# A change to a kernel

A Trainium2 kernel in raw Bass. Each change is traced through the code before it is run; then its result is given, and at the end why.

## The inputs

From the reference program:

~~~python
D_MODEL = 2048
BATCH = 1
SEQ = 256
DEPTH = 1
DIFF_HEADS = 8
DIFF_D = 64
NSA_HEADS = 8
NSA_KV = 2
NSA_GROUP = NSA_HEADS // NSA_KV
NSA_DK = 128
NSA_DV = 128
CMP_LEN = 32
CMP_STRIDE = 16
CMP_HIDDEN = 256
SLC_LEN = 64
SLC_TOPK = 16
WINDOW = 512
N_BUCKETS = 32
MAX_DISTANCE = 128
D_FF = 5632
CONV_W = 3
Q_BLOCK = 128
EPS = 1e-6
NEG = -1e30
FORCE = 1e30
TINY = 1e-30
DIFF_QK = DIFF_HEADS * 2 * DIFF_D
DIFF_V = DIFF_HEADS * 2 * DIFF_D
NSA_Q = NSA_HEADS * NSA_DK
NSA_K = NSA_KV * NSA_DK
NSA_V = NSA_KV * NSA_DV
N_GATES = NSA_HEADS * 3
SPLIT_SIZES = (DIFF_QK, DIFF_QK, DIFF_V, NSA_Q, NSA_K, NSA_V, NSA_K, NSA_V, NSA_K, NSA_V, N_GATES)
IN_COLS = 2 * DIFF_QK + DIFF_V + NSA_Q + 3 * (NSA_K + NSA_V) + N_GATES
MIX_WIDTH = DIFF_HEADS * 2 * DIFF_D + NSA_HEADS * NSA_DV
ATTN_WIDTH = D_MODEL // 2
HEAD_DIM = 64
N_Q_HEADS = ATTN_WIDTH // HEAD_DIM
N_KV_HEADS = 2
GROUP = N_Q_HEADS // N_KV_HEADS
KV_WIDTH = N_KV_HEADS * HEAD_DIM
WINDOW_2 = 128
BLOCK = 128
def setup_inputs(seed=0):
    out = dict(first_inputs(seed))
    for name, value in second_inputs(seed + 1).items():
        if name != "x":
            out[name + "_2"] = value
    return out
def setup_inputs(seed=0):
    import zlib
    import numpy as np
    out = dict(_drawn_inputs(seed))
    spreads = {}
    factors = {'lambda_q2': 8.0,
     'cmp_pos_k': 8.0,
     'conv_b': 5.884,
     'rnn_lb_logits_2': 8.0,
     'rnn_norm_gain_2': 3.908}
    for name, (base, spread) in spreads.items():
        noise = np.random.default_rng([zlib.crc32(name.encode()), seed]).standard_normal(out[name].shape)
        drawn = base * np.exp(spread * noise) if base else spread * noise
        out[name] = __import__('jax').numpy.asarray(drawn.astype(out[name].dtype))
    for name, factor in factors.items():
        out[name] = (out[name] * factor).astype(out[name].dtype)
    return out
~~~

## The kernel

This version passes the check below. Parts that the changes do not touch are left out, as marked.

~~~python
import math
import numpy as np
import concourse.bass as bass
from concourse import mybir
from contextlib import ExitStack
F32 = mybir.dt.float32
F32R = mybir.dt.float32r
ALU = mybir.AluOpType
ACT = mybir.ActivationFunctionType
AX = mybir.AxisListType
P = 128
D = 2048
S = 256
# ... lines 14 to 23 left out
CMP_LEN, CMP_STRIDE, HID = 32, 16, 256
# ... lines 25 to 49 left out
def plan():
    out, n, acc, up = {}, 0, 0, 0
    order = [("in1", "tok", 12, 8), ("cmp", "raw", 1, 16), ("out1", "tok", 4, 8),
             ("up1a", "feat", 12, FT), ("down1a", "tok", 4, 12), ("up1b", "feat", 10, FT), ("down1b", "tok", 4, 10),
             ("in2", "tok", 11, 8), ("out2", "tok", 4, 8),
             ("up2a", "feat", 8, FT), ("down2a", "tok", 4, 16), ("up2b", "feat", 8, FT), ("down2b", "tok", 4, 16)]
    for name, kind, blocks, tiles in order:
        out[name] = Gemm(kind, n, blocks, tiles, up if kind == "feat" else acc, int(name in ("up1b", "down1b", "up2b", "down2b")))
# ... lines 58 to 69 left out
def shape_constants():
    i = np.arange(P)
    c = {}
    c["ident"] = np.eye(P, dtype=np.float32)
# ... lines 74 to 109 left out
def build(nc, w, out, scratch, roots):
# ... lines 111 to 113 left out
    def ev(name):
        if name not in sems:
            sems[name] = ctx.enter_context(nc.semaphore(name))
        return sems[name]
    with ctx:
# ... lines 119 to 124 left out
        ident = sb("ident", [P, P])
        grow = sb("grow", [P, D])
        cols = sb("cols", [P, 96])
        posT = sb("posT", [P, 2, CMP_LEN])
        convT = sb("convT", [P, 4, 2 * F1 // P])
# ... lines 130 to 145 left out
        part = sb("part", [P, 2, HID], F32, mixer1)
# ... lines 147 to 152 left out
        hankel = grow[:, :].rearrange("p (h j) -> p h j", h=8)
# ... lines 154 to 159 left out
        blocks = grow[:, :].rearrange("p (v l g c) -> p v l g c", v=2, l=CMP_LEN, g=NKV)
# ... lines 161 to 201 left out
        lowsum = grow[:, 0:4 * S].rearrange("p (a s) -> p a s", a=4)
        post = grow[:, 4 * S:8 * S].rearrange("p (a s) -> p a s", a=4)
        PS = ctx.enter_context(nc.psum_tensor("PS", [P, 8, 512], F32))
# ... lines 205 to 228 left out
        WT = {"in1": (w["w_in"][0], 0), "out1": (w["w_out"][0], 0),
              "down1a": (w["w_down"][0], 0), "down1b": (w["w_down"][0], 24),
              "in2": (w["w_in_2"][0], 0), "out2": (w["w_out_2"][0], 0),
# ... lines 232 to 234 left out
        PAIRS = {"in1": 5, "out1": 2, "down1a": 2, "down1b": 0, "in2": 5, "out2": 2, "down2a": 2, "down2b": 2}
# ... lines 236 to 240 left out
        def tok_order(eng, name, tile, take, before, defer, extra, ahead, beside=None):
# ... lines 242 to 282 left out
        def _(sp):
# ... lines 284 to 286 left out
            def tok_block(name, i, b, base):
                m, k0 = WT[name]
                col, _, _, wd = place(name, i, b)
# ... lines 290 to 316 left out
            tok("out1")
# ... lines 318 to 320 left out
            tok("down1b")
            tok("in2")
            tok("out2")
# ... lines 324 to 333 left out
        def _(pool):
# ... lines 335 to 386 left out
            pool.dma_start(grow[:, :], w["post_mix_norm"][0:1, :].broadcast_to((P, D))).then_inc(ev("grow_in"), 16)
# ... lines 388 to 392 left out
            pool.dma_start(grow[:, :], w["post_ffn_norm"][0:1, :].broadcast_to((P, D))).then_inc(ev("grow_in"), 16)
            inv_sqrt(5, small[:, 4:6], small[:, 2:4], 2)
            pool.wait_ge(ev("resid"), 4 * TT)
            pool.dma_start(grow[:, :], w["mix_post_gain_2"][0:1, :].broadcast_to((P, D))).then_inc(ev("grow_in"), 16)
# ... lines 397 to 407 left out
            pool.dma_start(grow[:, :], w["mlp_post_gain_2"][0:1, :].broadcast_to((P, D))).then_inc(ev("grow_in"), 16)
# ... lines 409 to 412 left out
        NORMED = {"out1": 0, "down1b": 1, "out2": 2, "down2b": 3}
# ... lines 414 to 416 left out
        def _(act):
# ... lines 418 to 424 left out
            def tok(name, dst, before=None, defer=False, then_first=None, beside=None):
# ... lines 426 to 434 left out
                def take(i, b):
                    col, nb, bank, wd = place(name, i, b)
# ... lines 437 to 443 left out
                    if name in NORMED:
                        for t in range(TT):
                            src = yacc[:, t, span(col, wd)] if dst == "squares of sums" else PS[:, 2 * bank + t, 0:wd]
                            last = nc.scalar.activation(junk[:, 2 * bank + t, :], src, ACT.Square, accum_out=parts[:, t, span(nb, 1)])
                        last.then_inc(ev("part"), 1)
                        return
                    for t in range(TT):
                        rs = small[:, 4 + t:5 + t] if name == "in2" else 1.0
                        last = nc.scalar.activation(dst[:, t, span(col, wd)], PS[:, 4 * g.turned + 2 * bank + t, 0:wd], ACT.Copy, scale=rs)
# ... lines 453 to 457 left out
                if name not in NORMED:
# ... lines 459 to 477 left out
            def feat(name, conv, before=None, beside=None):
# ... lines 479 to 490 left out
                def first_tap(i):
# ... lines 492 to 494 left out
                    for a in range(4):
                        f = i * 2 + (2 * (g.acc if name == "up1b" else 0) + a % 2 + F1 // P * (a // 2))
                        nc.scalar.activation(post[:, a, :], pre[:, a, 2:2 + S], ACT.Identity,
                                             scale=convT[:, 2, span(f, 1)], bias=convT[:, 3, span(f, 1)])\
# ... lines 499 to 529 left out
                def tail(part):
                    if part == 0:
                        low_sums(g.blocks - 1, 1)
                    if part == 1 and conv:
                        first_tap(g.blocks - 1)
                    if part == 2:
# ... lines 536 to 541 left out
            act.dma_start(ident[:, :], w["ident"]).then_inc(ev("ident_in"), 16)
# ... lines 543 to 561 left out
            def compress(s):
                if s in (4, 8):
                    v = s // 4 - 1
                    act.wait_ge(ev("tile_used"), used(G["cmp"].first + STAGES * (v + 1)))
                    nc.scalar.activation(part[:, v, :], PS[:, 6 + v, 0:HID], ACT.Copy).then_inc(ev("part_out"), 1)
# ... lines 567 to 592 left out
            first_tiles("out1")
# ... lines 594 to 600 left out
            tok("out1", "squares", then_first="up1a")
# ... lines 602 to 605 left out
            tok("down1b", "squares of sums", before=last_up, then_first="in2")
# ... lines 607 to 667 left out
            first_tiles("out2")
# ... lines 669 to 675 left out
            tok("out2", "squares", then_first="up2a")
# ... lines 677 to 682 left out
        def _(dve):
# ... lines 684 to 689 left out
            def tok(name, add, before=None, extra=None, then_first=None, beside=None):
# ... lines 691 to 697 left out
                def take(i, b):
                    col, nb, bank, wd = place(name, i, b)
                    if add:
                        dve.wait_ge(ev("tile_used"), used((nb + 1) * g.tiles + g.first))
                        for t in range(TT):
                            last = nc.vector.tensor_tensor(yacc[:, t, span(col, wd)], PS[:, 4 * g.turned + 2 * bank + t, 0:wd],
                                                           yacc[:, t, span(col, wd)], ALU.add)
                        last.then_inc(ev("acc_free"), 1)
                    dve.wait_ge(ev("grow_in"), 16 * (NORMED[name] + 1))
                    dve.wait_ge(ev("part"), nb + (4 * NORMED[name] + 1))
                    for t in range(TT):
                        src = yacc[:, t, span(col, wd)] if add else PS[:, 2 * bank + t, 0:wd]
                        last = nc.vector.tensor_tensor(yacc[:, t, span(col, wd)], src, grow[:, span(col, wd)], ALU.mult)
                    if not add:
                        last.then_inc(ev("acc_free"), 1)
                tok_order(dve, name, tile, take if name in NORMED else None, before, False, extra,
                          None if then_first is None else lambda: first_tiles(then_first), beside)
            def feat(name, conv, before=None, beside=None):
# ... lines 716 to 732 left out
                def taps(i):
                    for tap, name_ in ((1, "tap_mid"), (0, "conv_done")):
# ... lines 735 to 738 left out
                        for a in range(4):
                            f = i * 2 + (2 * (g.acc if name == "up1b" else 0) + a % 2 + F1 // P * (a // 2))
                            last = nc.vector.scalar_tensor_tensor(post[:, a, :], pre[:, a, tap:tap + S],
                                                                  convT[:, tap, span(f, 1)], post[:, a, :],
# ... lines 743 to 779 left out
                def tail(part):
                    if part == 0:
                        join(g.blocks - 1, 1)
                    if part == 1 and conv:
                        taps(g.blocks - 1)
                    if part == 2:
# ... lines 786 to 791 left out
            def root_of_x(k, n):
# ... lines 793 to 798 left out
                for t in range(TT):
                    nc.vector.tensor_scalar(diag[:, t, :], ident[:, :], small[:, 4 + t:5 + t], None, ALU.mult)\
# ... lines 801 to 812 left out
            def residual(name, n):
                dve.wait_ge(ev("part"), 4 * NORMED[name] + 4)
# ... lines 815 to 837 left out
            nc.vector.tensor_copy(convT[:, :, :], PS[:, 6, :].rearrange("p (j f) -> p j f", j=4)[:, :, 0:88])
# ... lines 839 to 969 left out
            first_tiles("out1")
# ... lines 971 to 977 left out
            tok("out1", False, then_first="up1a")
            residual("out1", 3)
# ... lines 980 to 984 left out
            dve.wait_ge(ev("acc_free"), 2 + G["down1b"].acc)
            tok("down1b", True, before=last_up, then_first="in2")
            residual("down1b", 5)
# ... lines 988 to 1067 left out
            first_tiles("out2")
# ... lines 1069 to 1080 left out
                nc.vector.tensor_tensor(proj2[:, t, C_IR:C_IR + 1024], proj2[:, t, C_FR:C_FR + 1024],
                                        proj2[:, t, C_GR:C_GR + 1024], ALU.mult).then_inc(ev("mixed2"), 1)
            split_turned("mix2")
            tok("out2", False, then_first="up2a")
            residual("out2", 9)
            split_turned("n4")
            last_up = feat("up2a", False, beside=root_beside(5, 10))
            tok("down2a", False, before=last_up)
            last_up = feat("up2b", False, before=nothing)
            dve.wait_ge(ev("acc_free"), 2 + G["down2b"].acc)
            tok("down2b", True, before=last_up)
            residual("down2b", 11)
        @block.tensor
        def _(pe):
            def tok(name, lhs, up=None, turned=None, extra=None):
                g, pairs = G[name], PAIRS[name]
                T = g.tiles
                def one(i, b, base):
                    _, nb, bank, wd = place(name, i, b)
                    pe.wait_ge(ev("acc_free"), nb + (g.acc + 1))
                    for j in range(T):
                        if turned is not None and b == 0:
                            pe.wait_ge(ev("actlo_" + turned), max(4, TC * (j + 1)))
                        if up is not None and b == 0 and j == T - (2 if up.startswith("up2") else 1):
                            pe.wait_ge(ev("g_lo"), 1 + G[up].acc + G[up].blocks)
                        s = (b * T + j) % SPLITS
                        pe.wait_ge(ev("lo_done"), base + (j + 1 + STAGES))
                        for c in range(TC):
                            k = TC * j + c
                            h, l = whi[:, s, c * wd:(c + 1) * wd], wlo[:, s, c * wd:(c + 1) * wd]
                            for t in range(TT):
                                o = PS[:, 4 * g.turned + 2 * bank + t, 0:wd]
                                ah, al = lhs[:, k, t * P:(t + 1) * P], lhs[:, k, S + t * P:S + (t + 1) * P]
                                nc.tensor.matmul(o, ah, h, start=k == 0, stop=False)
                                nc.tensor.matmul(o, ah, l, start=False, stop=False)
                                last = nc.tensor.matmul(o, al, h, start=False, stop=k == TC * T - 1)
                        last.then_inc(ev("tile_used"), 1)
                if up is not None:
                    pe.wait_ge(ev("pre_done"), 1 + G[up].acc + G[up].blocks)
                    pe.wait_ge(ev("g_lo"), G[up].acc + G[up].blocks)
                if pairs:
                    with pe.Fori(0, pairs) as i:
                        for b in range(2):
                            one(i, b, i * (2 * T) + (g.first + b * T))
                for b in range(2 * pairs, g.blocks):
                    if extra is not None:
                        extra(b)
                    one(None, b, g.first + b * T)
            def feat(name, down=None, turned=None):
                g = G[name]
                with pe.Fori(0, g.blocks // 2) as r:
                    for s in range(2):
                        i = r * 2 + s
                        pe.wait_ge(ev("pre_done"), i + (g.acc + 1))
                        if s == 1 and down is not None:
                            pe.wait_ge(ev("acc_free"), 2 + G[down].acc + G[down].blocks)
                        for j in range(FT):
                            if turned is not None and s == 0:
                                pe.wait_ge(ev("actlo_" + turned), min(FC * (j + 1), KC))
                            pe.wait_ge(ev("lo_done"), i * FT + (g.first + j + 1 + STAGES))
                            for c in range(FC):
                                k = j % (FT // 2) * FC + c
                                for f in range(2):
                                    o = PS[:, 4 * (s ^ g.turned) + 2 * (j // (FT // 2)) + f, :]
                                    at = slice(c * FW + f * P, c * FW + (f + 1) * P)
                                    nc.tensor.matmul(o, whi[:, j % SPLITS, at], actT[:, k, :], start=k == 0, stop=False)
                                    last = nc.tensor.matmul(o[:, S:2 * S], wlo[:, j % SPLITS, at], actT[:, k, 0:S],
                                                            start=False, stop=k == KC - 1)
                            last.then_inc(ev("tile_used"), 1)
            def turn(name, ready, n):
                if ready != "resid":
                    pe.wait_ge(ev(ready), n)
                for c in range(KC):
                    if ready == "resid" and c % 8 == 0:
                        pe.wait_ge(ev("resid"), n + (c // 8 + 1) * TT)
                    for t in range(TT):
                        at = (c % 2) * S + t * P
                        if ready == "diag":
                            last = nc.tensor.matmul(PS[:, c // 2, at:at + P], src_of(name, t, c), diag[:, t, :], start=True, stop=True)
                        else:
# ... lines 1161 to 1166 stand in the diff
            pe.wait_ge(ev("ident_in"), 16)
            pe.wait_ge(ev("vecs_in"), 16 * 7)
            pe.wait_ge(ev("more_vecs_in"), 16 * 7)
            nc.tensor.transpose(PS[:, 7, 0:90], vecs[0:90, 0, :], ident[0:90, 0:90])
            nc.tensor.transpose(PS[:, 7, 128:192], vecs[0:64, 1, :], ident[0:64, 0:64])
            for j in range(4):
                last = nc.tensor.transpose(PS[:, 6, j * P:j * P + 88], vecs[0:88, 2 + j, :], ident[0:88, 0:88])
            last.then_inc(ev("vecs_mm"), 1)
            pe.wait_ge(ev("cols"), 1)
            def bias_rows(b):
                k = b - G["in1"].blocks + 2
                if k >= 0:
                    pe.wait_ge(ev("flip_in"), 16)
                    pe.wait_ge(ev("hankel_in"), 16 * (k + 1))
                    pe.wait_ge(ev("actlo_n1"), KC)
                    if k:
                        pe.wait_ge(ev("bias_done"), 4)
                    for n in range(4):
                        nc.tensor.matmul(PS[:, 4 + n, :], flip, hankel[:, 2 * n:2 * n + 2, :].rearrange("p h j -> p (h j)"),
                                         start=True, stop=True).then_inc(ev("bias_mm"), 1)
            turn("n1", "diag", 2)
            tok("in1", actT, turned="n1", extra=bias_rows)
            pe.wait_ge(ev("acc_free"), 2 + G["in1"].blocks)
            pe.wait_ge(ev("bias_done"), 8)
            COLS = ([C_DQ + c * P for c in range(8)] + [C_DK + c * P for c in range(8)] + [C_NQ + c * P for c in range(8)]
                    + [c0 + g * P for c0 in (C_KC, C_VC, C_KS, C_KW) for g in range(NKV)])
            for m, n in enumerate(TURN1):
                if m >= 8:
                    pe.wait_ge(ev("qt_d" if m % 2 else "qt_a"), (m - 8) // 2 + 1)
                for c in range(2):
                    for t in range(TT):
                        at = COLS[2 * n + c]
                        last = nc.tensor.transpose(PS[:, m % 8, c * S + t * P:c * S + (t + 1) * P],
                                                   proj[:, t, at:at + P], ident[:, :])
                last.then_inc(ev("qt_mm"), 1)
            pe.wait_ge(ev("qt_a"), 8)
            pe.wait_ge(ev("qt_d"), 8)
            def hidden():
                pe.wait_ge(ev("part_out"), 2)
                for n in range(4):
                    last = nc.tensor.matmul(PS[:, 6, n * 32:(n + 1) * 32], part[:, n // 2, n % 2 * P:(n % 2 + 1) * P], stack[:, :],
                                            start=True, stop=True)
                last.then_inc(ev("hidden_mm"), 1)
            def compress(s):
                g = G["cmp"]
                if 1 <= s <= g.tiles // 2:
                    pe.wait_ge(ev("tile_used"), used(g.first + 2 * s))
                    pe.sem_inc(ev("lo_done"), 2)
                if s < g.tiles // 2:
                    v = s // 4
                    pe.wait_ge(ev("blocks_done"), 4 * (v + 1) + 1)
                    for j in (2 * s, 2 * s + 1):
                        pe.wait_ge(ev(f"landed{j % STAGES}"), 16 * ((g.first + j) // STAGES + 1))
                        for l in range(FC):
                            k = FC * (j % STAGES) + l
                            last = nc.tensor.matmul(PS[32 * l:32 * l + 32, 6 + v, 0:HID],
                                                    blocks[:, v, k, :, :].rearrange("p g c -> p (g c)"),
                                                    stage[:, j % STAGES, l * HID:(l + 1) * HID],
                                                    start=j % STAGES == 0, stop=j % STAGES == STAGES - 1)
                        last.then_inc(ev("tile_used"), 1)
                if s == 8:
                    pe.wait_ge(ev("stack_in"), 16)
                    hidden()
                    pe.wait_ge(ev("w2_in"), 32)
                    pe.wait_ge(ev("hid_done"), 1)
                    for a in range(2):
                        nc.tensor.matmul(PS[:, 7, 0:32], w2[:, 0, a, :], hid[:, 0, a, :], start=a == 0, stop=a == 1)
                    for g in range(NKV):
                        for a in range(2):
                            last = nc.tensor.matmul(PS[0:NC, 7, (2 + g) * P:(3 + g) * P], hid[:, 1, a, g * 16:g * 16 + NC],
                                                    w2[:, 1, a, :], start=a == 0, stop=a == 1)
                    last.then_inc(ev("kc_mm"), 1)
                if s == 9:
                    pe.wait_ge(ev("kc_out"), 1)
                    for n in range(HN * TT):
                        h, t = n // TT, n % TT
                        g = h // (HN // NKV)
                        last = nc.tensor.matmul(PS[:, 7, n * 16:n * 16 + NC], QT[:, 16 + h, t * P:(t + 1) * P],
                                                kcT[:, g * 16:g * 16 + NC], start=True, stop=True)
                    last.then_inc(ev("cmp_mm"), 1)
                if s == 10:
                    pe.wait_ge(ev("cmp_probs"), 1)
            def branch(s):
                if s < HD:
                    return [(QT[64 * m:64 * m + 64, s, :], QT[64 * m:64 * m + 64, 8 + s, :]) for m in range(2)], C_DV + s * P
                h, kind = (s - HD) // 2, (s - HD) % 2
                g = h // (HN // NKV)
                return [(QT[:, 16 + h, :], QT[:, 28 + 2 * kind + g, :])], (C_VS, C_VW)[kind] + g * P
            for s in range(NBR + 3):
                if s < NBR:
                    if s >= 2:
                        pe.wait_ge(ev("max1"), s - 1)
                    for m, (q, k) in enumerate(branch(s)[0]):
                        nc.tensor.matmul(PS[:, 2 * (s % 2) + m, 0:P], q[:, 0:P], k[:, 0:P], start=True, stop=True)
                        last = nc.tensor.matmul(PS[:, 2 * (s % 2) + m, P:SK], q[:, P:S], k[:, 0:S], start=True, stop=True)
                    last.then_inc(ev("log_mm1"), 1)
                compress(s)
                if 2 <= s < NBR + 2:
                    r = s - 2
                    pe.wait_ge(ev("probs1"), r + 1)
                    if r >= 1:
                        pe.wait_ge(ev("pt_out1"), r if r <= HD else r - 1)
                    src = probs[:, r % 2, :] if r < HD else scores[:, r % 2, 0, :]
                    for b in range(3):
                        last = nc.tensor.transpose(PS[:, bank_of(4, r), b * P:(b + 1) * P], src[:, b * P:(b + 1) * P], ident[:, :])
                    if r >= HD:
                        last = nc.tensor.transpose(PS[0:NC, bank_of(4, r), SK:SK + P], pcs[:, (r - HD) // 2, (r - HD) % 2, :], ident[:, :])
                    last.then_inc(ev("pt_mm1"), 1)
                if s >= 3:
                    r = s - 3
                    pe.wait_ge(ev("pt_out1"), r + 1)
                    if r >= 1:
                        pe.wait_ge(ev("o_out1"), r if r <= HD else r - 1)
                    v = branch(r)[1]
                    pt, o = probsT[:, r % 2, :], PS[:, bank_of(5, r), :]
                    if r >= HD:
                        nc.tensor.matmul(o[:, 2 * P:3 * P], pcT[:, r % 2, :], vc[:, (r - HD) // HN, :], start=True, stop=True)
                    nc.tensor.matmul(o[:, 0:P], pt[:, 0:P], proj[:, 0, v:v + P], start=True, stop=True)
                    nc.tensor.matmul(o[:, P:2 * P], pt[:, P:2 * P], proj[:, 0, v:v + P], start=True, stop=False)
                    nc.tensor.matmul(o[:, P:2 * P], pt[:, 2 * P:3 * P], proj[:, 1, v:v + P], start=False, stop=True)\
                        .then_inc(ev("pv_mm1"), 1)
# ... lines 1288 to 1299 stand in the diff
            pe.wait_ge(ev("kdup"), 1)
            for m, n in enumerate(TURN2):
                if m >= 8:
                    pe.wait_ge(ev("qt2_d" if m % 2 else "qt2_a"), (m - 8) // 2 + 1)
                for c in range(2):
                    for t in range(TT):
                        if n == 4:
                            src = kdup[:, t, c, :, :].rearrange("p u d -> p (u d)")
                        else:
                            at = C_QA + (2 * n + c) * P if n < 4 else C_QR + (2 * n + c - 16) * P
                            src = proj2[:, t, at:at + P]
                        last = nc.tensor.transpose(PS[:, m % 8, c * S + t * P:c * S + (t + 1) * P], src, ident[:, :])
                last.then_inc(ev("qt2_mm"), 1)
            pe.wait_ge(ev("qt2_a"), 7)
            pe.wait_ge(ev("qt2_d"), 6)
            pe.wait_ge(ev("ln_done"), 1)
            pe.wait_ge(ev("f_done"), 1)
            for n in range(4):
                for k in range(4):
                    h, t = 4 * (n % 2) + k, n // 2
                    last = nc.tensor.transpose(PS[:, n, k * P:(k + 1) * P], lnf[:, h, t * P:(t + 1) * P], ident[:, :])
                last.then_inc(ev("logf_mm"), 1)
            pe.wait_ge(ev("logf_out"), 4)
            def window_scores(s):
                if s >= 1:
                    pe.wait_ge(ev("max2"), s)
                rows = slice(64 * (s % 2), 64 * (s % 2) + 64)
                q, k = QT2[rows, s // 2, :], QT2[rows, 8 + s // (HA // NKV), :]
                nc.tensor.matmul(PS[:, 6, 0:P], q[:, 0:P], k[:, 0:P], start=True, stop=True)
                nc.tensor.matmul(PS[:, 6, P:SK], q[:, P:S], k[:, 0:S], start=True, stop=True).then_inc(ev("log_mm2"), 1)
            def window_turn(r):
                pe.wait_ge(ev("exp2"), r + 1)
                if r >= 1:
                    pe.wait_ge(ev("o_out2"), r)
                for b in range(3):
                    last = nc.tensor.transpose(PS[:, 7, b * P:(b + 1) * P], scores2[:, r % 2, b * P:(b + 1) * P], ident[:, :])
                last.then_inc(ev("pt_mm2"), 1)
            def window_values(r):
                pe.wait_ge(ev("pt_out2"), r + 1)
                v = C_VA + r // (HA // NKV) * 64
                pt, o = probsT2[:, r % 2, :], PS[:, 7, SK:SK + P]
                nc.tensor.matmul(o[:, 0:64], pt[:, 0:P], proj2[:, 0, v:v + 64], start=True, stop=True)
                nc.tensor.matmul(o[:, 64:P], pt[:, P:2 * P], proj2[:, 0, v:v + 64], start=True, stop=False)
                nc.tensor.matmul(o[:, 64:P], pt[:, 2 * P:3 * P], proj2[:, 1, v:v + 64], start=False, stop=True)\
                    .then_inc(ev("pv_mm2"), 1)
            NR = HR * TT
            pe.wait_ge(ev("key_done"), 1)
            pe.wait_ge(ev("mix2_in"), 64)
            def exponents(n):
                h, t = n // TT, n % TT
                if n >= 1:
                    pe.wait_ge(ev("fac"), n)
                lf = logf[:, t, h, :]
                nc.tensor.matmul(PS[:, 0, :], lf, sums[:, 0:4, :].rearrange("p l t -> p (l t)"), start=True, stop=True)
                nc.tensor.matmul(PS[:, 1, 0:3 * P], lf, sums[:, 4:7, :].rearrange("p l t -> p (l t)"), start=True, stop=True)
                nc.tensor.matmul(PS[:, 1, 3 * P:4 * P], lf, sums[:, 7 + t, :], start=True, stop=True).then_inc(ev("exps_mm"), 1)
            exponents(0)
            for n in range(NR + 3):
                if 1 <= n <= NR:
                    r = n - 1
                    h, t = r // TT, r % TT
                    pe.wait_ge(ev("qf"), r + 1)
                    pe.wait_ge(ev("kf"), r + 1)
                    if r >= 1:
                        pe.wait_ge(ev("masked"), r)
                    if t == 1:
                        pe.wait_ge(ev("kcross_done"), h + 1)
                        if h >= 1:
                            pe.wait_ge(ev("cross_out"), h)
                        nc.tensor.matmul(PS[:, 4, 0:P], kcross[:, :], qf[:, 7, :], start=True, stop=True).then_inc(ev("cross_mm"), 1)
                    for l in range(8):
                        lhs = kf[:, l, :] if l < 7 else QT2[:, 24 + h, t * P:(t + 1) * P]
                        rhs = qf[:, l, :] if l < 7 else QT2[:, 16 + h, t * P:(t + 1) * P]
                        last = nc.tensor.matmul(PS[:, 2 + l // 4, (l % 4) * P:(l % 4 + 1) * P], lhs, rhs, start=True, stop=True)
                    last.then_inc(ev("att_mm"), 1)
                if n < HA:
                    window_scores(n)
                if n >= 3:
                    r = n - 3
                    h, t = r // TT, r % TT
                    pe.wait_ge(ev("att_out"), r + 1)
                    if r >= 1:
                        pe.wait_ge(ev("o_out"), r)
                    v = C_IR + h * P
                    if t == 0:
                        nc.tensor.matmul(PS[:, 5, 0:P], attT[:, r % 2, :], proj2[:, 0, v:v + P], start=True, stop=True).then_inc(ev("o_mm"), 1)
                    else:
                        nc.tensor.matmul(PS[:, 5, 0:P], attT[:, r % 2, :], proj2[:, 1, v:v + P], start=True, stop=False)
                        pe.wait_ge(ev("cross_out"), h + 1)
                        nc.tensor.matmul(PS[:, 5, 0:P], crossT[:, :], proj2[:, 0, v:v + P], start=False, stop=True).then_inc(ev("o_mm"), 1)
                if 2 <= n < HA + 2:
                    window_turn(n - 2)
                if n + 1 < NR:
                    exponents(n + 1)
                if 2 <= n < HA + 2:
                    window_values(n - 2)
            pe.wait_ge(ev("o_out"), NR)
# ... lines 1397 to 1402 stand in the diff
            tok("down2a", gT2, "up2a")
            feat("up2b", "down2a")
            tok("down2b", gT2, "up2b")
_INS = ["x", "pre_mix_norm", "w_in", "lambda_q1", "lambda_k1", "lambda_q2", "lambda_k2", "diff_subln", "cmp_pos_k",
        "cmp_pos_v", "cmp_k_w1", "cmp_k_w2", "cmp_v_w1", "cmp_v_w2", "rel_bias", "w_out", "post_mix_norm",
        "pre_ffn_norm", "w_up", "conv_w", "conv_b", "w_down", "post_ffn_norm", "w_in_2", "attn_sinks_2",
        "attn_out_gain_2", "rnn_lb_logits_2", "rnn_norm_gain_2", "w_out_2", "mix_pre_gain_2", "mix_post_gain_2",
        "mlp_pre_gain_2", "mlp_post_gain_2", "w_up_2", "w_down_2"]
def kernel(**inputs):
    import concourse.bacc as bacc
    from concourse.bass_utils import run_bass_kernel_spmd
    nc = bacc.Bacc("TRN2", target_bir_lowering=False, num_devices=1)
    arrays, w = {}, {}
    for name in _INS:
        a = np.ascontiguousarray(inputs[name])
        arrays[f"in_{name}"] = a
        w[name] = nc.dram_tensor(f"in_{name}", a.shape, F32, kind="ExternalInput").ap()
    for name, a in shape_constants().items():
        arrays[f"const_{name}"] = a
        w[name] = nc.dram_tensor(f"const_{name}", a.shape, F32, kind="ExternalInput").ap()
    out = nc.dram_tensor("out", (1, S, D), F32, kind="ExternalOutput").ap()
    scratch = nc.dram_tensor("bias_by_distance", (16, SK), F32, kind="Internal").ap()
    roots = nc.dram_tensor("root_rows", (TT, P), F32, kind="Internal").ap()
    build(nc, w, out, scratch, roots)
    r = run_bass_kernel_spmd(nc, [arrays], core_ids=[0])
    return r.results[0]["out"]
~~~

## The check

Each version is built for the chip and then run in the instruction-level simulator with its race detector on. The run must end, and the outputs must be finite and agree with the reference within bounds. A version can fail by a data race, a semaphore race, a deadlock, NaN or inf, wrong values, a read of memory that it has not written, or a refusal by the build. The simulator fills memory that was never written with NaN and refuses most reads of bytes that still belong to an earlier tile.

## Change 1, to the kernel above

~~~diff
--- before.py
+++ after.py
@@ -1161,6 +1161,11 @@
                             last = nc.tensor.transpose(PS[:, c // 2, at:at + P], src_of(name, t, c), ident[:, :])
                     if c % 2:
                         last.then_inc(ev("turned_" + name), 1)
+            def idle_matmuls(name, bank):
+                pe.wait_ge(ev("grow_in"), 16 * (NORMED[name] + 1))
+                pe.wait_ge(ev("part"), 4 * NORMED[name] + 3)
+                for _ in range(6):
+                    nc.tensor.matmul(PS[:, bank, :], ident[:, :], grow[:, 0:512], start=True, stop=True)
             pe.sem_inc(ev("tile_used"), SPLITS)
             pe.wait_ge(ev("tab_in"), 32)
             nc.tensor.matmul(PS[0:16, 5, 0:SK], tab, hot, start=True, stop=True).then_inc(ev("urow_mm"), 1)
@@ -1288,12 +1293,14 @@
             pe.wait_ge(ev("o_out1"), NBR)
             turn("mix1", "mixed1", 2)
             tok("out1", actT, turned="mix1")
+            idle_matmuls("out1", 4)
             pe.wait_ge(ev("acc_free"), 2 + G["out1"].acc + G["out1"].blocks)
             turn("n2", "resid", 0)
             feat("up1a", turned="n2")
             tok("down1a", gT1, "up1a")
             feat("up1b", "down1a")
             tok("down1b", gT1, "up1b")
+            idle_matmuls("down1b", 0)
             turn("n3", "resid", 4)
             tok("in2", actT, turned="n3")
             pe.wait_ge(ev("acc_free"), 2 + G["in2"].acc + G["in2"].blocks)
@@ -1397,6 +1404,7 @@
             pe.wait_ge(ev("ssq"), 4)
             turn("mix2", "mixed2", 4)
             tok("out2", actT, turned="mix2")
+            idle_matmuls("out2", 4)
             pe.wait_ge(ev("acc_free"), 2 + G["out2"].acc + G["out2"].blocks)
             turn("n4", "resid", 8)
             feat("up2a", turned="n4")
~~~

### Trace

1. Hunk 1 defines `idle_matmuls(name, bank)`: PE waits on `grow_in` and `part`, then issues six fp32 matmuls of `ident` by `grow[:, 0:512]` into one whole bank, with no increment. Hunk 2 calls it after `tok("out1")` on bank 4 and after `tok("down1b")` on bank 0. Hunk 3 calls it after `tok("out2")` on bank 4.

2. Are the operands legal? `ident` is [128,128] and the moving slice is [128,512], both SBUF fp32. The output is 512 fp32, exactly one 2 KiB bank. Each matmul has `start=True`, so no old partial sum matters. The result is overwritten by later turns, so it cannot reach an output by value.

3. Can the waits deadlock? `NORMED` gives out1=0, down1b=1, out2=2. The waits are `grow_in` 16, 32, 48 and `part` 3, 7, 11. ACT's `last.then_inc(ev("part"), 1)` runs once per block, four blocks each, reaching 4, 8, 12. DVE waits on the same gain loads and on part `nb + (4 * NORMED[name] + 1)`. The third block's square needs only matmuls already ahead of the helper on PE, so the waits can be met.

4. Is bank 4 in use at out1? The gemm writes `4 * g.turned + 2 * bank + t` with turned 0: banks 0 to 3. Its ACT and DVE readers use `2 * bank + t`. The mix1 turn used bank 4 at c=8,9. The gemm waited `actlo_mix1` up to KC in its first block, before the helper. The conversion body is left out, but this is its completion count for all chunks. out2 has the same banks and the wait on mix2.

5. Is bank 0 in use at down1b? Its turned is 1, so it accumulates in 4 to 7, and the squares read `yacc`. up1b with s=1 used banks 0 to 3; the opening wait `pre_done >= 1 + G[up].acc + G[up].blocks` covers the feature banks' consumption. down1a also used 0 to 3, and `feat("up1b", "down1a")` waits for its `acc_free` at s=1 before overwriting them. The next `turn("n3")` writes bank 0 from the same PE, whose matmuls complete in program order. Bank 0 is free of these uses.

6. Who overwrites `grow` after out1? `lowsum` and `post` alias it, covering columns 0 to 2047. Their first new contents derive from up1a products issued after the helper. The Trainium skill's TensorE page states that MATMULs start and complete in program order, so a completed up1a tile implies the six reads are done. The later `post_ffn_norm` load has its preceding waits left out; no fault is claimed there.

7. Who overwrites `grow` after down1b? Pool's printed sequence is: load `post_ffn_norm` (grow_in 32), `inv_sqrt(5, ...)`, `pool.wait_ge(ev("resid"), 4 * TT)`, then `pool.dma_start(grow[:, :], w["mix_post_gain_2"]...)`. With TT=2 the wait is 8. A turn consumes four resid counts: n2 starts at 0, n3 at 4, so 8 marks the end of residual 2.

8. Does resid 8 imply the helper has finished? DVE's last down1b block waits for `tile_used` of the last gemm tile, adds, waits `part` 8 and multiplies by `grow`; `residual("down1b", 5)` waits `part` 8. Those chains start at the last gemm matmul, which precedes the helper. The helper increments nothing. The next PE signals come from `turn("n3")`, itself waiting for resid 6 then 8, and in2 products; none is needed to produce resid 8 in the printed chain.

9. Run it at the last block, nb=3: PE completes the gemm tile, then may hold at `part` 7 or start matmul 1 of 6. ACT brings `part` to 8, DVE finishes the residual, Pool sees resid 8 and issues the gain DMA. PE may still stream columns 0 to 511. The read and the DMA write share those bytes with no wait from PE to Pool. DVE's own reads of `grow` are covered by resid; PE's new reads are not.

10. Could `grow_in` itself be ambiguous? DVE has waited for 32 before resid 8, so the third load's increments follow a satisfied 32. No semaphore fault follows. For out2, the waits before `mlp_post_gain_2` are left out.

11. The bank and deadlock questions close. The standing fault is the down1b helper's unsignalled read of `grow` against Pool's `mix_post_gain_2` load. Values would probably stay right, since the product is discarded, so the race detector should be what reports it. A left-out residual line that waited on PE would be the only escape.

Verdict before the run: it fails with a data race (chance of passing: 12 in 100).

### Result

The version failed with a data race.

~~~text
RaceCondition: Single-core race (core 0)
WRITE(grow) without proper synchronization with prior op READ(grow) which is PE instruction #5925, but this WRITE is only synchronized with PE instructions through #5919. The current op is SDMA packets on SWDGE queue 0 (qPoolDynamic) engines 0,1,2,3,4,5,6,7,8,9,10,11,12,13,14,15 (#27 on engine 0).
Prior Instruction I-11415 :  PE Matmult out=[dt.float32@PS_set:[[4096, 128], [1, 512]]] in=[dt.float32@grow_set:[[2048, 128], [1, 512]], dt.float32@ident_set:[[128, 128], [1, 128]]] start_tensor_calc=True stop_tensor_calc=True tile_size=(128, 128) tile_position=(0, 0) 
Current Instruction I-1861 :  PL DMACopy wait:S[resid]>=8 out=[dt.float32@grow_set:[[2048, 128], [1, 2048]]] in=[dt.float32@in_mix_post_gain_2_set:[[0, 128], [1, 2048]]] queue=qPoolDynamic mode=Copy oob_is_err=True cce_op=AluOpType.bypass single_packet=False ant_dge_precooked=False  update:S[grow_in]+=16
~~~

## Trying a fix

Step 8 found it, and step 9 gives the order: PE #5925 is the sixth matmul of `idle_matmuls("down1b", 0)`, while Pool's I-1861, the `mix_post_gain_2` load behind `resid` >= 8, knows PE only through #5919. A repair can carry the helper's completion to Pool; the printed `mlp_post_gain_2` load needs the same edge.

~~~diff
--- before.py
+++ after.py
@@ -394,4 +394,5 @@
             inv_sqrt(5, small[:, 4:6], small[:, 2:4], 2)
             pool.wait_ge(ev("resid"), 4 * TT)
+            pool.wait_ge(ev("idle_mm"), 2)
             pool.dma_start(grow[:, :], w["mix_post_gain_2"][0:1, :].broadcast_to((P, D))).then_inc(ev("grow_in"), 16)
             pool.dma_start(far[:, :], w["far"]).then_inc(ev("mix2_in"), 16)
@@ -406,4 +407,5 @@
             root_rows(10, 2)
             pool.wait_ge(ev("g_lo"), 1 + 22 + 16)
+            pool.wait_ge(ev("idle_mm"), 3)
             pool.dma_start(grow[:, :], w["mlp_post_gain_2"][0:1, :].broadcast_to((P, D))).then_inc(ev("grow_in"), 16)
             inv_sqrt(11, small[:, 4:6], small[:, 2:4], 2)
@@ -1166,5 +1168,6 @@
                 pe.wait_ge(ev("part"), 4 * NORMED[name] + 3)
                 for _ in range(6):
-                    nc.tensor.matmul(PS[:, bank, :], ident[:, :], grow[:, 0:512], start=True, stop=True)
+                    last = nc.tensor.matmul(PS[:, bank, :], ident[:, :], grow[:, 0:512], start=True, stop=True)
+                last.then_inc(ev("idle_mm"), 1)
             pe.sem_inc(ev("tile_used"), SPLITS)
             pe.wait_ge(ev("tab_in"), 32)
~~~

The last matmul of each helper raises `idle_mm` to 1, 2, 3 in PE order, so Pool's waits for 2 and 3 cover every read of `grow` before its overwrite. The helpers need only `grow_in` 32 and 48 from earlier loads and `part` 7 and 11, so no cycle appears. One semaphore is added. The remaining risk is a fault after the down1b helper that the stopped run never reached, likely small. Chance of passing: 92 in 100.

The patched version passed the check.

The patched version passed, though not on a chip. The patch cures the reported race and gives up the freedom of that load to overlap the helper. "needs the same edge" is not shown and is probably wrong: the diff prints `pool.wait_ge(ev("g_lo"), 1 + 22 + 16)` before the `mlp_post_gain_2` load. That is the count which `tok("down2b", gT2, "up2b")` waits for near the end of its first block, and PE issues the up2b products after the out2 helper. The lines that raise `g_lo` are left out, and the new wait for 3 was not tested alone. "cover every read of `grow` before its overwrite" is false: the `post_ffn_norm` load and the writes of `lowsum` and `post` wait on no `idle_mm`.

## Why change 1 failed

A wait orders only what came before the increments it counts, and engines synchronize only through semaphores, as the Trainium skill's architecture page states. Before the change PE had no read of `grow` here, and DVE's reads came before the `resid` increments.

On a chip the unordered accesses would be real, but the products are discarded: nothing printed reads bank 0 before `turn("n3")` overwrites it. The DMA only writes `grow`, so a stale or mixed read would change no output.

The trace in hindsight. The forecast of the trace was right. Steps 7 to 9 decided it, and they hold.

Steps 4 to 7 and step 10 leaned in part on left-out lines. Step 5 gives too much to the opening `pre_done` wait. In `feat`, block i waits for `i + (g.acc + 1)` before it reuses the banks of block i - 2, so by the same count the opening wait need cover only the last block but one, which used banks 4 to 7. The last up1b block used banks 0 to 3; the later wait in `one` for `g_lo` at `1 + G[up].acc + G[up].blocks` is the better ground for up1b's use of bank 0, although the lines that raise both semaphores are left out. The first result settles step 11's doubt: no hidden residual line ordered PE's last helper read before the load. The patched version keeps the helpers on banks 4 and 0 and passes, which supports the bank findings in steps 4 and 5 for the simulator.

The load of `post_ffn_norm` and the writes of `lowsum` and `post` for up1a come before the reported load. Neither run reported them against the reads after out1, and the patched version adds no wait before them. The pass also covers the writes of `lowsum` and `post` after out2, which got no new wait either. The failing run stopped at the down1b pair, so no run shows whether the `mlp_post_gain_2` load would have been reported without its new wait; the `g_lo` wait printed before it makes that unlikely.

To carry over. When a filler instruction reads a buffer that is later reloaded, check that the reload's wait depends on the completion of the filler, or of a later instruction that cannot complete before it, and not only on the last useful instruction before it.
